# Modulated transformer block with convolution mixers and a gated feed-forward network

A Trainium2 kernel in Tile, and a series of changes to it. Each change is traced through the code, then its result is given.

The kernel keeps activations as 128-partition tiles in two halves of 512 columns and splits nearly every matmul operand into a high and a low part, so that `mm3` forms a product from three matmuls accumulated in PSUM. Large projections run as duals of seven block products in the order of `PRODUCTS`, whose operand sums are made beforehand on VectorE, on GpSimdE or by accumulating DMAs and whose results are read by the evac functions. Most weights follow the order of `plan`: `fetch` loads and splits them ahead, and `next_w` hands them out. Activation operands, two `m1` tiles and `tot` share tag `t`, while the first `ada` tiles and the `u`, `sc` and `cv` tiles share tag `uc`. Tile orders data accesses and slot reuse, and `tc.issue_after` adds issue order between instructions of one engine.

## The inputs

The reference program's inputs, by name, type and shape:

~~~text
x: float32 [1, 1024, 1024]
c: float32 [1, 1024]
w_ada: float32 [1, 1024, 6144]
b_ada: float32 [1, 6144]
norm_mix_g: float32 [1, 1024]
w_in: float32 [1, 1024, 7168]
conv_short_w: float32 [1, 3, 1024]
w_short_out: float32 [1, 1024, 1024]
conv_conf_w: float32 [1, 31, 1024]
conv_conf_b: float32 [1, 1024]
conf_ln_g: float32 [1, 1024]
conf_ln_b: float32 [1, 1024]
w_conf_out: float32 [1, 1024, 1024]
w_o: float32 [1, 1024, 1024]
norm_ffn_g: float32 [1, 1024]
w_ffn_in: float32 [1, 1024, 5632]
w_ffn_out: float32 [1, 2816, 1024]
final_norm_g: float32 [1024]
~~~

## The kernel

This version passes the check below. Parts that the changes do not touch are left out, as marked.

~~~python
from contextlib import ExitStack, contextmanager
import numpy as np
import concourse.bass as bass
import concourse.tile as tile
from concourse import mybir
from concourse._compat import with_exitstack
F32 = mybir.dt.float32
F32R = mybir.dt.float32r
AF = mybir.ActivationFunctionType
ALU = mybir.AluOpType
P = 128
D = 1024
T = 1024
H = 512
KC = D // P
DFF = 2816
FC = DFF // P
SK = 3
CK = 31
EPS = 1e-6
LN_EPS = 1e-5
V_GMIX, V_GFFN, V_GFIN, V_LNG, V_LNB, V_CB = (8 * i for i in range(6))
V_SW = 48
V_CW = V_SW + SK * KC
V_ADA = V_CW + CK * KC
NV = V_ADA + 48
ADA_ORDER = [b for k in range(KC) for b in (8 + k, k)] + list(range(16, 48))
LEAD = 7
GATES = 3
BEGUN = 2
WHOLE = 3
CLOCK = (10, 3, (5,), 9, 4)
KEPT = 3
SECOND = [*range(KC - KEPT, KC), *range(KC - KEPT)]
SQ_PARTS = (4, 2, 2)
X1_AT = 5
SUM_AT = (X1_AT + 1, 1)
AHEAD = 2
S2_AT = (2, 3, 4)
PAIRS = [
# ... lines 41 to 45 left out
CONV_FROM, CONV_DUALS = 1.0, 11.2
NORM_AT = (1, 2)
RSTD_AT = 3
LAG = 2
APART = 3
POOL_LAST = (1, 4, 7)
PRODUCTS = "1265734"
GROUPS = 3, 4, 4
FIRST = [sum(GROUPS[:g]) for g in range(len(GROUPS))]
PIECES = [(0, 512), (512, 256), (768, 256)]
LAST_PRODUCTS = "12674"
FILL = 248
@with_exitstack
def block_kernel(ctx: ExitStack, tc: tile.TileContext, x0, xT, c, vecs, ada, w_first, w_plain, w_duals,
                 w_short, w_conf, w_o, w_fi, w_fo0, w_fo1, outT):
    nc = tc.nc
    def pool(name, bufs, **kw):
        return ctx.enter_context(tc.tile_pool(name=name, bufs=bufs, **kw))
    def open_pool(name, bufs, stack=None, **kw):
        p = tc.tile_pool(name=name, bufs=bufs, reuse_waits="tile", **kw)
        return p, (stack.enter_context(p) if stack else p.__enter__())
    def close(*pools):
        for p, _ in reversed(pools):
            p.__exit__(None, None, None)
# ... lines 70 to 82 left out
    def ps_tile(name):
        return psp.tile([P, H], F32, tag="ps", name=name)
    def ps2_tile(name):
        return ps2p.tile([P, H], F32, tag="ps2", name=name)
    def hl_tile(name, dt=F32R):
        return tp.tile([P, H], dt, tag="t", name=name)
    def s_tile(name, dt=F32):
        return hl_tile(name, dt)
    def g_tile(name):
        return gsp.tile([P, H], F32, tag="gs", name=name)
    def f32(t):
        return t.bitcast(F32)
    halves = (slice(0, H), slice(H, T))
    nc.gpsimd.memset(fill.tile([P, FILL], F32, name="fill"), 0.0)
    vec = cp.tile([P, NV], F32, name="vec")
    cs = cp.tile([P, D], F32, name="cs")
    ones = cp.tile([P, P], F32, name="ones")
    nc.vector.memset(ones, 1.0)
    eps1 = cp.tile([P, 1], F32, name="eps1")
    nc.vector.memset(eps1, EPS)
    eps2 = cp.tile([P, 1], F32, name="eps2")
    nc.vector.memset(eps2, LN_EPS)
    mod = cp.tile([P, 48], F32, name="mod")
    naff1 = cp.tile([P, KC], F32, name="naff1")
    aff2 = cp.tile([P, KC], F32, name="aff2")
    ng = cp.tile([P, V_LNG], F32, name="ng")
    wsum = cp.tile([P, CK // 2 * KC], F32, name="wsum")
    def col(base, k):
        return vec[:, base + k : base + k + 1]
    def modc(i):
        return mod[:, i : i + 1]
    raws = [rawp] * 3 + [rawbp] * 2
    def raw_tile(n=1024, home=None):
        if home is None:
            raws.append(raws.pop(0))
        return (home or raws[-1]).tile([P, 1024], F32, tag="raw", name="raw")[:, :n]
    def load(src, n=1024, home=None):
        raw = raw_tile(n, home)
        with tc.issue_after(x1_load[0]) if x1_load else ExitStack():
            load.ins = nc.sync.dma_start(raw, src).ins
        return raw
    x1_load = []
    pool_los = []
    def weights(src, n=1024, after=(), lo_engine=nc.vector):
        return split_w(load(src, n), n, after, lo_engine)
    def split_w(raw, n, after=(), lo_engine=nc.vector):
        wh = whp.tile([P, 1024], F32R, tag="wh", name="wh")[:, :n]
        wl = wlp.tile([P, 1024], F32R, tag="wl", name="wl")[:, :n]
        with ExitStack() as order:
            for ins in after:
                order.enter_context(tc.issue_after(ins))
            hi = nc.scalar.copy(wh, raw)
            lo = lo_engine.tensor_tensor(wl, raw, f32(wh), ALU.subtract)
        split_w.hi, split_w.lo = hi.ins, lo.ins
        if n == T and lo_engine is nc.gpsimd:
            pool_los.append((hi.ins, lo.ins))
        return wh, wl
    def dual_units(mats, n, early=0, eng=nc.vector):
        a = {}
        def get(*blocks):
            for b in blocks:
                a[b] = load(mats[("11", "12", "21", "22").index(b)], n)
# ... lines 145 to 153 left out
        def begin():
# ... lines 155 to 161 left out
            a["s2"] = s2p.tile([P, T], F32, tag="x1", name="s2")[:, :n]
# ... lines 163 to 165 left out
        def unit_begun(m):
# ... lines 167 to 172 left out
            return split_w(a[{"1": "11", "2": "12", "6": "s2", "5": "s1", "7": "21", "3": "12", "4": "22"}[m]], n, (), eng)
        def unit(m, after=None):
            if "s2" in a:
                return unit_begun(m)
            if early == 2:
                get(*{"1": ("11",), "2": ("12",), "6": ("21", "22", "11"), "3": ("12",), "4": ("22",)}.get(m, ()))
            elif early:
                get(*{"1": ("11",), "2": ("12", "21", "22", "11")}.get(m, ()))
            elif m == "1":
                get("11", "12", "21", "22")
            if m in "12":
                w = split_w(a["1" + m], n, (), eng)
                if eng is nc.gpsimd:
                    sums("13" if m == "1" else "2")
                return w
            if m == "6" and eng is not nc.gpsimd:
                sums("132", after)
            if m == "3":
                eng.tensor_tensor(a["12"], a["12"], a["11"], ALU.add)
            return split_w(a[{"6": "11", "5": "s1", "7": "21", "3": "12", "4": "22"}[m]], n, (), eng)
        return {m: (lambda *after, m=m: unit(m, *after)) for m in PRODUCTS} | {"begin": begin()}
    def apart_units(mats, eng, on_eng=PRODUCTS, after=None):
        a = {}
        def add(out, x, y):
            unit.eng.tensor_tensor(out, x, y, ALU.add)
            return out
        def get(b):
            return load(mats[("11", "12", "21", "22").index(b)])
        def unit(m):
            unit.eng = eng if m in on_eng else nc.gpsimd
            if m in "12":
                raw = get("1" + m)
            elif m == "6":
                for b in ("21", "22", "11"):
                    a[b] = get(b)
                with tc.issue_after(after()) if after else ExitStack():
                    a["s1"] = add(a["22"], a["21"], a["22"])
                    if "6" in on_eng:
                        raw = a["s2"] = add(raw_tile(), a["11"], a["s1"])
                    else:
                        a["s3"] = add(a["21"], a["21"], a["11"])
                        raw = a["s2"] = add(a["11"], a["11"], a["s1"])
            elif m == "7":
                raw = a["s3"] if "s3" in a else add(a["21"], a["21"], a["11"])
            elif m == "3":
                raw = get("12")
                add(raw, raw, a["s2"])
            else:
                raw = a["s1"] if m == "5" else get("22")
            return split_w(raw, 1024, (), unit.eng)
        return {m: (lambda m=m: unit(m)) for m in PRODUCTS}
    def added_units(mats):
        a = {}
        mat = dict(zip(("11", "12", "21", "22"), mats))
        def add(raw, b):
            nc.gpsimd.dma_start(raw, mat[b], accum_op=ALU.add)
            return raw
        def unit(m):
            if m == "6":
                a["s1"] = add(load(mat["22"]), "21")
                raw = a["s2"] = load(mat["11"])
                nc.vector.tensor_tensor(raw, raw, a["s1"], ALU.add)
            elif m == "7":
                raw = add(load(mat["21"]), "11")
            elif m == "3":
                raw = add(a["s2"], "12")
            else:
                raw = a["s1"] if m == "5" else load(mat[{"1": "11", "2": "12", "4": "22"}[m]])
            return split_w(raw, 1024)
        return {m: (lambda m=m: unit(m)) for m in PRODUCTS}
    plan = [None] * KC
    plan += [(w_plain[0], 1024)]
    n_duals = len(PAIRS) // 2
    win_units = [apart_units([w_duals[d, m] for m in range(4)], nc.vector, PRODUCTS if d == 0 else "125" if d == 1 else "12",
                             (lambda: t_split.ins) if d == 1 else None) for d in range(BEGUN + 1)]
    win_units += [dual_units([w_duals[d, m] for m in range(4)], 1024, eng=nc.gpsimd) for d in range(BEGUN + 1, n_duals)]
    win_order = [(BEGUN, m) for m in "12"] + [(d, m) for d in range(BEGUN + 1) for m in PRODUCTS[2:]]
    win_order += [(d, m) for d in range(BEGUN + 1, n_duals) for m in PRODUCTS]
    plan += [win_units[d][m] for d, m in win_order]
    ya_order = [(d, m) for m in "12" for d in range(2)] + [(d, m) for d in range(2) for m in PRODUCTS[2:]]
    ya_units = [added_units([w_short[d, m] for m in range(4)]) for d in range(2)]
    plan += [ya_units[d][m] for d, m in ya_order]
    plan += [(w[k], 1024) for w in (w_conf, w_o) for ks in (range(KC), SECOND[KEPT:]) for k in ks]
    ready = []
    def next_w(ahead=AHEAD):
        fetch(ahead + 1)
        return ready.pop(0)
    def fetch(n):
        while plan and len(ready) < n:
            unit = plan.pop(0)
            ready.append(unit() if callable(unit) else weights(*unit))
    def modulation(i, raw=None):
        if raw is None:
            raw = load(ada[i])
        else:
            nc.sync.dma_start(raw, ada[i])
        modulation_of(i, raw)
    def modulation_of(i, raw):
        b = ADA_ORDER[i]
        nc.vector.tensor_tensor_reduce(
            out=raw, in0=raw, in1=cs, scale=1.0, scalar=col(V_ADA, b),
            op0=ALU.mult, op1=ALU.add, accum_out=modc(b),
        )
    def affine(dst, k, sc, gains, g):
        nc.vector.scalar_tensor_tensor(
            out=dst[:, k : k + 1], in0=modc(sc + k), scalar=1.0, in1=gains[:, g + k : g + k + 1],
            op0=ALU.add, op1=ALU.mult,
        )
    def mm3(outs, wsl, w, xs, first, last, again=False):
        if w[1] is None:
            for ps, x in zip(outs, xs):
                mm3.ins = nc.tensor.matmul(ps, w[0][:, wsl], x, start=first, stop=last, skip_group_check=again).ins
            return
        wh, wl = w[0][:, wsl], w[1][:, wsl]
        for ps, (xh, xl) in zip(outs, xs):
            nc.tensor.matmul(ps, wh, xh, start=first, stop=False, skip_group_check=again)
            nc.tensor.matmul(ps, wh, xl, start=False, stop=False, skip_group_check=again)
        for ps, (xh, _) in zip(outs, xs):
            mm3.ins = nc.tensor.matmul(ps, wl, xh, start=False, stop=last, skip_group_check=again).ins
    def col_block(w, act, hs, name):
        outs = [ps_tile(f"{name}{h}") for h in hs]
        for k in range(KC):
            mm3(outs, slice(k * P, k * P + P), w, [act[k][h] for h in hs], k == 0, k == KC - 1)
        return outs
    def product(banks, m, t, evac=None, between=None, y_tile=ps2_tile, z_tile=ps_tile, onto=""):
        w = next_w()
        b = {"1": "x", "6": "x", "7": "x", "4": "x", "2": "y", "5": "z", "3": "z"}[m]
        n = len(t)
        for p in range(2):
            if (b, p) not in banks:
                banks[b, p] = {"x": ps_tile, "y": y_tile, "z": z_tile}[b](b)
            ps = banks[b, p]
            for k in range(n):
                c0 = (p * n + k) * P
                mm3([ps], slice(c0, c0 + P), w, [t[k]], m in "125" and m not in onto and k == 0, k == n - 1, m in "6734" + onto)
            if evac:
                evac(p, m, ps)
            if between and p == 0:
                between()
    def split(src, tile_of, name):
        hi, lo = tile_of(name + "h", dt=F32R), tile_of(name + "l", dt=F32R)
        nc.scalar.copy(hi, src)
        split.ins = nc.vector.tensor_tensor(lo, src, f32(hi), ALU.subtract).ins
        return hi, lo
    def t_pair(name):
        return hl_tile(name + "h"), hl_tile(name + "l")
    def t_split(src, hi, lo):
        t_split.act = nc.scalar.copy(hi, src).ins
        t_split.ins = nc.vector.tensor_tensor(lo, src, f32(hi), ALU.subtract).ins
    def minus(out, a, b):
        nc.vector.scalar_tensor_tensor(out=out, in0=a, scalar=-1.0, in1=b, op0=ALU.mult, op1=ALU.subtract)
    def rstd_start(ss, eps, name, n=H, tile_of=g_tile):
        r, t = tile_of(name + "r")[:, :n], tile_of(name + "t")[:, :n]
        ss = ss[:, :n]
        act = nc.scalar.activation(r, ss, AF.Abs_reciprocal_sqrt, bias=eps)
        return ss, eps, r, t, act.ins
    def rstd_end(ss, eps, r, t, exp):
        nc.vector.scalar_tensor_tensor(out=t, in0=r, scalar=-0.5, in1=r, op0=ALU.mult, op1=ALU.mult)
        nc.vector.scalar_tensor_tensor(out=t, in0=ss, scalar=eps, in1=t, op0=ALU.add, op1=ALU.mult)
        rstd_end.ins = nc.vector.scalar_tensor_tensor(out=r, in0=t, scalar=1.5, in1=r, op0=ALU.add, op1=ALU.mult).ins
        return r
    def rstd_square(begun):
        ss, eps, r, q, _ = begun
        nc.scalar.activation(q, r, AF.Square, scale=0.5 ** 0.5)
        return ss, r, q
    def rstd_negative(ss, r, q, t=None):
        t = q if t is None else t
        nc.vector.scalar_tensor_tensor(out=t, in0=ss, scalar=EPS, in1=q, op0=ALU.add, op1=ALU.mult)
        nc.vector.scalar_tensor_tensor(out=r, in0=t, scalar=1.5, in1=r, op0=ALU.subtract, op1=ALU.mult)
        return r
    def load_rsqrt(ins):
        with tc.issue_after(ins):
            act = nc.scalar.activation(cp.tile([P, 1], F32, name="rs"), ones[:, :1], AF.Abs_reciprocal_sqrt)
        load_rsqrt.ins = act.ins
    def modulate(src, r, scale, shift, name, begun=None, later=None):
        begin = nc.vector.scalar_tensor_tensor(
            out=src, in0=src if begun is None else begun, scalar=scale, in1=r, op0=ALU.mult, op1=ALU.mult
# ... lines 350 to 366 left out
    def first_w(k):
        w = next_w(min(AHEAD, KC - 1 - k))
        if k >= KC - KEPT:
            kept.append(w)
        return w
    def second_w(i):
        if i < KEPT:
            fetch(i)
            return kept.pop(0)
        return next_w()
    def first_operands(act, n=2):
        return [(second_w(i), act(i)) for i in range(n)]
    def row_blocks(act, n, name, ops, unit, joined=2, half_way=None, whole=LEAD):
        outs = [(ps_tile if o < 6 else ps2_tile)(f"{name}{o}") for o in range(n)]
        ops, first = list(ops), None
# ... lines 382 to 413 left out
    def norm_start(acc, name, n=H, tile_of=g_tile, ss_tile=ps_tile):
        ss = ss_tile("ss")
        acc = acc if isinstance(acc, list) else [acc]
        for t in acc:
            norm_start.ins = nc.tensor.matmul(ss[:, :n], ones, t, start=t is acc[0], stop=t is acc[-1]).ins
        return rstd_start(ss, eps1, name, n, tile_of)
    u = []
    gate_dram = {(b, j): dram.tile([P, T], F32, name=f"gate_{b}{j}") for b in "ab" for j in range(KC)}
    def uc_tile(name, n=T + CK - 1, dt=F32):
        return ucp.tile([P, T + CK - 1], dt, tag="uc", name=name)[:, :n]
    def u_tile(j):
        t = uc_tile(f"u{j}")
        nc.vector.memset(t[:, : CK - 1], 0.0)
        return t
    def gate(b, j, h, ps):
        sig = g_tile("sig")
        nc.scalar.activation(sig, ps, AF.Sigmoid)
        nc.scalar.dma_start(gate_dram[b, j][:, halves[h]], sig)
    def keep_clock(ins, n, src=None, wide=False):
        t = ps2_tile("clock")
        lhs, src = (ones_r[:, :P], ones_r) if wide else (ones, ones if src is None else src[:, :P])
        for _ in range(n):
            with tc.issue_after(ins) if ins else ExitStack():
                ins = nc.tensor.matmul(t[:, : src.shape[-1]], lhs, src, start=True, stop=True).ins
        keep_clock.ins = ins
    hT = [[None, None] for _ in range(KC)]
    crow = diffp.tile([P, T + CK - 1], F32, tag="diff", name="diff")[:1, :D]
# ... lines 441 to 446 left out
    nc.scalar.activation(cp.tile([P, 1], F32, name="si"), ones[:, :1], AF.Silu)
# ... lines 448 to 482 left out
    def lead_w(k):
        if k < WHOLE:
            return load(w_first[k], LEAD * P), None
        w = weights(w_first[k], LEAD * P, modulate.ins[:1])
        if k >= KC - KEPT:
            kept.append(w)
        return w
    def first_x():
        nonlocal rx_0
        ss, r, q = rx_0
        y, t = x[0, 0], s_tile("newton")
        begin = nc.vector.scalar_tensor_tensor(out=y, in0=xin[0], scalar=naff1[:, :1], in1=r, op0=ALU.mult, op1=ALU.mult)
        nc.vector.scalar_tensor_tensor(out=t, in0=ss, scalar=EPS, in1=q, op0=ALU.add, op1=ALU.mult)
        keep_clock(keep_clock.ins, 1, t)
        keep_clock(keep_clock.ins, CLOCK[4], wide=True)
        nc.vector.scalar_tensor_tensor(out=y, in0=t, scalar=1.5, in1=y, op0=ALU.subtract, op1=ALU.mult)
        act = nc.vector.tensor_scalar(y, y, modc(0), None, ALU.add)
        with tc.issue_after(act.ins):
            begin = nc.vector.scalar_tensor_tensor(out=r, in0=t, scalar=1.5, in1=r, op0=ALU.subtract, op1=ALU.mult)
        rx_0 = r
        modulate.ins = begin.ins, act.ins, begin.ins
        return y
    def act_x(k, h=0):
        nonlocal rx_0, rx_1
        if h == 0:
            with ExitStack() as after:
                after.enter_context(tc.issue_after(squares_x.ins[1] if k in (0, X1_AT + 2) else modulate.ins[0]))
                if k == X1_AT + 2:
                    x1_load.append(act_x.last)
                    after.enter_context(tc.issue_after(x1_load[0]))
                for i in range(2 * k, 2 * k + 2):
                    modulation(i, ucp.tile([P, T + CK - 1], F32, tag="uc", name="ada")[:, :D])
            affine(naff1, k, 8, ng, V_GMIX)
            x[k, 0] = s_tile(f"x{k}0")
            if k == 0:
                return first_x()
        whole = h == 0 and k < WHOLE
        with tc.issue_after(los[-2]) if len(los) > 1 else ExitStack():
            hT[k][h] = modulate(x[k, h], rx_1 if h else rx_0, naff1[:, k : k + 1], modc(k),
                                None if whole else f"h{k}{h}", None if h else xin[k], shifts if h else None)
        if h:
            los.append(modulate.ins[2])
            for _ in range(len(shifts) if len(los) == KC else 2 * (len(los) > KEPT + 1)):
                with tc.issue_after(modulate.ins[1]):
                    shifts.pop(0)()
        if h == 0:
            if k == X1_AT:
                for i in range(KC):
                    x[i, 1] = s_tile(f"x{i}1")
                    act_x.last = nc.sync.dma_start(x[i, 1], xT[i, :, halves[1]]).ins
            elif k == X1_AT + 1:
                with tc.issue_after(modulate.ins[2]), tc.issue_after(modulate.ins[1]):
                    rx_1 = squares_x([x[i, 1] for i in range(KC)])
            elif k == X1_AT + 2:
                with tc.issue_after(modulate.ins[2]):
                    rx_1 = rstd_negative(*rx_1)
            if whole:
                return x[k, 0]
        return hT[k][h]
    los, shifts = [], []
    def sum_x1():
        nonlocal rx_1
        with tc.issue_after(mm3.ins), tc.issue_after(modulate.ins[1]):
            rx_1 = rstd_square(norm_start(rx_1, "rx1", ss_tile=ps2_tile))
        return norm_start.ins
    act_x.sum = sum_x1
    def again_w(i):
        if i < KEPT:
            return kept.pop(0)
        return next_w(1 if i < KC - 2 else AHEAD)
    rx_1 = None
    KH = KC // 2
    sc = [None] * KC
    q_dram = {}
    def q_store(j):
        q_dram[j] = dram.tile([P, T], F32, name=f"q{j}")
        nc.sync.dma_start(q_dram[j], sc[j])
    def short_conv(j, p, banks):
        sc[j] = uc_tile(f"sc{j}", T)
        for h, ps in enumerate(banks):
            nc.scalar.activation(ps, p[:, h * H : (h + 1) * H], AF.Copy, scale=col(V_SW, j))
        for h, ps in enumerate(banks):
            for s in range(1, SK):
# ... lines 566 to 568 left out
                )
    reads = []
    def plus(out, ps, b):
        plus.ins = nc.vector.tensor_tensor(out, ps, b, ALU.add).ins
    def times(out, a, b):
        plus.ins = nc.vector.tensor_tensor(out, a, b, ALU.mult).ins
    def minus_times(out, a, b):
        plus.ins = nc.vector.scalar_tensor_tensor(out=out, in0=a, scalar=-1.0, in1=b, op0=ALU.mult, op1=ALU.mult).ins
    late = []
    def run_late(ins):
        with tc.issue_after(ins):
            while late:
                late.pop(0)()
    def win_evac(d, pairs, banks):
        st = [{} for _ in pairs]
# ... lines 584 to 596 left out
        def evac(i, m, ps):
            plus.ins = None
            read(i, m, ps)
            if plus.ins:
                reads.append((d + (2 * PRODUCTS.index(m) + i + 1) / (2 * len(PRODUCTS)), plus.ins))
        def read(i, m, ps):
# ... lines 603 to 618 left out
            elif m == "7":
                z = banks["y", i] if kind == "q" else e["z"]
                plus(z, ps, e["z"])
                if kind == "g":
                    late.append(lambda: nc.scalar.activation(z, z, AF.Sigmoid, scale=-1.0))
                elif kind == "q":
                    minus_times(sc[j + 1][:, halves[1]], z, sc[j + 1][:, halves[1]])
            elif m == "3":
# ... lines 627 to 636 left out
                else:
                    late.append(lambda: nc.scalar.activation(b, b, AF.Sigmoid))
            elif kind == "u":
                nc.scalar.activation(ps, ps, AF.Sigmoid, scale=-1.0)
                times(e["b"][0], ps, e["b"][0])
            elif kind == "p":
                minus_times(e["b"][0], ps, e["b"][0])
                late.append(lambda: short_conv(j, e["p"], [banks["x", p] for p in range(2)]))
            elif kind == "q":
                minus_times(sc[j + 1][:, halves[0]], ps, sc[j + 1][:, halves[0]])
                for n in range(2):
                    q_store(j + n)
            else:
                nc.scalar.activation(e["c"][0], ps, AF.Sigmoid, scale=-1.0)
                late.append(lambda: [nc.scalar.dma_start(gate_dram[g], t) for g, t in zip((j, *rest), e["t"])])
        return evac
    plan[:KC] = [lambda k=k: weights(w_first[k][:, : GATES * P], GATES * P, [modulate.ins[0]]) for k in SECOND[KEPT:]]
    win_banks = [{} for _ in range(BEGUN)]
    begun = [win_evac(d, PAIRS[2 * d : 2 * d + 2], win_banks[d]) for d in range(BEGUN)]
    m1 = diffp.tile([P, T + CK - 1], F32, tag="diff", name="m1")
    m1 = [m1[:, s] for s in halves] + [s_tile("m1") for _ in range(2)]
    def half_way(i, ps):
        with tc.issue_after(modulate.ins[1]):
            nc.scalar.copy(m1[i], ps)
    ops = ()
    for h in range(2):
        lead = row_blocks(act_x if h == 0 else lambda i: act_x(SECOND[i], 1), GATES if h else LEAD, "lead", ops,
                          again_w if h else lead_w, 1 + h, None if h else half_way, GATES)
        if h == 0:
            ops = [(again_w(i), xs) for i, xs in ((i, act_x(SECOND[i], 1)) for i in range(3))]
        if h:
            for k in range(WHOLE):
                with tc.issue_after(modulate.ins[2]):
                    hT[k][0] = split(x[k, 0], hl_tile, f"h{k}0")
        for j, ps in enumerate(lead):
            if j < GATES:
                gate("b", j, h, ps)
            else:
                begun[(j - GATES) // 2]((j - GATES) % 2, "2", ps)
    th = {m: [None] * KH for m in PRODUCTS}
    for k in range(KH):
        (b11, b12), (b21, b22) = ((x[i, 0], x[i, 1]) for i in (k, k + KH))
        th["1"][k], th["2"][k], th["3"][k] = hT[k][0], hT[k + KH][0], hT[k + KH][1]
        nc.vector.tensor_tensor(b11, b11, b12, ALU.subtract)
        t2 = hl_tile("t2", dt=F32)
        minus(t2, b11, b22)
        minus(b21, t2, b21)
        if k == 0:
            nc.vector.tensor_tensor(b12, b22, b12, ALU.subtract)
        th["6"][k] = t_pair("t2")
        t_split(t2, *th["6"][k])
    x1_load.clear()
    for h, ps in enumerate(col_block(next_w(), hT, (0, 1), "gb")):
        gate("b", GATES, h, ps)
    fetch(AHEAD + 1)
    ring = [[ps_tile("bank") for _ in range(2)] for _ in "xyz"]
    for n, banks in enumerate(win_banks):
        banks.update({(b, p): ring[i][p] for b, i in (("x", n), ("z", 1 - n)) for p in range(2)})
    for p in range(2):
        nc.scalar.copy(win_banks[0]["x", p], m1[p])
    for m, i, h in (("5", 0, 0), ("7", 0, 1), ("4", KH, 0)):
        for k in range(KH):
            if m == "7" and k:
                nc.vector.tensor_tensor(x[k, 1], x[k + KH, 1], x[k, 1], ALU.subtract)
            th[m][k] = t_pair("t")
            t_split(x[k + i, h], *th[m][k])
    reads.append((0.0, t_split.ins))
    tq = {m: [None] * KH for m in PRODUCTS}
    b = {}
    def q_load(i, h):
        for k in range(KH):
            b[i, h, k] = g_tile("q01") if (i, h) == (0, 1) else hl_tile(f"q{i}{h}")
            nc.sync.dma_start(f32(b[i, h, k]), q_dram[k + KH * i][:, halves[h]])
    def q_split(m):
        for k in range(KH):
            if m in "123":
                src = lo = b["123".index(m) > 0, m == "3", k]
                hi = hl_tile(f"q{m}h")
            else:
                src = b[m, k]
                hi, lo = t_pair(f"q{m}")
            nc.scalar.copy(hi, f32(src))
            with tc.issue_after(reads[-1][1]):
                nc.vector.tensor_tensor(lo, f32(src), f32(hi), ALU.subtract)
            tq[m][k] = hi, lo
    def q_sum(m):
        for k in range(KH):
            b11, b12, b21, b22 = (f32(b[i, h, k]) if (i, h, k) in b else None for i in range(2) for h in range(2))
            b[m, k] = b[0, 1, k] if m == "7" else hl_tile(f"q{m}", F32)
            with tc.issue_after(reads[-1][1]):
                if m == "7":
                    nc.vector.tensor_tensor(b12, b22, b12, ALU.subtract)
                elif m == "5":
                    nc.vector.tensor_tensor(b[m, k], b11, b12, ALU.subtract)
                elif m == "6":
                    minus(b[m, k], b["5", k], b22)
                else:
                    minus(b[m, k], b["6", k], b21)
    q_steps = [
        lambda: q_load(0, 1), lambda: [q_load(0, 0), q_sum("5")], lambda: [q_load(1, 1), q_split("1")],
        lambda: q_load(1, 0), lambda: q_sum("6"), lambda: [q_sum("4"), q_split("2")], lambda: q_split("6"),
        lambda: [q_split("5"), q_sum("7")], lambda: q_split("7"), lambda: q_split("3"), lambda: q_split("4"),
# ... lines 739 to 742 left out
    cv_dram = [dram.tile([P, T], F32, name=f"cv{j}") for j in range(KC)]
    NE = (T + CK - 1) // 2
    TAPS = CK // 2 * 3 + 2
    def conv_at(j):
        return CONV_FROM + j * CONV_DUALS / KC
    def lo_at(t):
        at = 5 * (t - 1) if t < BEGUN + 1 else 5 * BEGUN + 7 * (t - BEGUN - 1)
        return pool_los[min(int(at) + 5, len(pool_los) - 1)]
    def read_at(t):
        return max((r for r in reads if r[0] <= t), key=lambda r: r[0])[1]
    def conv(j):
        eo = u[j].rearrange("p (n two) -> p n two", two=2)
        ev, od = eo[:, :, 0], eo[:, :, 1]
        diff = diffp.tile([P, T + CK - 1], F32, tag="diff", name="diff")
        d, e = diff[:, :NE], diff[:, NE : 2 * NE - 1]
        with tc.issue_after(read_at(conv_at(j))):
            nc.vector.tensor_tensor(d, ev, od, ALU.subtract)
            nc.vector.tensor_tensor(e, ev[:, 1:], od[:, : NE - 1], ALU.subtract)
        a0, a1 = ps2_tile("c0"), ps2_tile("c1")
        n = 0
        def tap(out, src, s, wt, acc):
            nonlocal n
            n += 1
            with tc.issue_after(read_at(conv_at(j + n / TAPS))):
                tap.ins = nc.vector.scalar_tensor_tensor(
                    out=out, in0=src[:, s : s + H], scalar=wt, in1=acc, op0=ALU.mult, op1=ALU.add
                ).ins
# ... lines 770 to 777 left out
            tap(eo[:, :H, 0] if s == CK // 2 else a0, d, s, col(V_CW + 2 * s * KC, j), a0)
    def add_conv(j):
        hi, lo = lo_at(conv_at(j + 1))
        with tc.issue_after(hi):
            nc.scalar.dma_start(cv_dram[j], u[j][:, :T])
        with tc.issue_after(lo):
            for h in range(2):
                nc.gpsimd.tensor_tensor(tot[h], tot[h], u[j][:, halves[h]], ALU.add)
    cv = []
    tot = [hl_tile(f"tot{h}", dt=F32) for h in range(2)]
    for t in tot:
        nc.gpsimd.memset(t, 0.0)
    def ln_mean():
        mu = []
        for h in range(2):
            mps = ps2_tile("mu")
            nc.tensor.matmul(mps, ones, tot[h], start=True, stop=True)
            mu.append(hl_tile(f"mu{h}", dt=F32))
            nc.scalar.activation(mu[h], mps, AF.Copy, scale=1.0 / D)
        return mu
    sqs = [None, None]
    def ln_square(j):
        cv.append(uc_tile(f"cv{j}", T))
        nc.sync.dma_start(cv[j], cv_dram[j])
        for h in range(2):
            nc.vector.tensor_tensor(cv[j][:, halves[h]], cv[j][:, halves[h]], mu[h], ALU.subtract)
            sq = g_tile("sq")
            nc.scalar.activation(sq, cv[j][:, halves[h]], AF.Square, scale=1.0 / 32.0)
# ... lines 806 to 809 left out
    def ln_rstd(sqs):
        rs = []
        for h in range(2):
            var = ps2_tile("var")
            nc.tensor.matmul(var, ones, sqs[h], start=True, stop=True)
            rs.append(rstd_start(var, eps2, f"rl{h}"))
        return [rstd_end(*r) for r in rs]
    win_banks.append({(b, p): ring[i][p] for b, i in (("x", 2), ("y", 1), ("z", 0)) for p in range(2)})
    win_banks += [{(b, p): ring[(d + i) % 3][p] for i, b in enumerate("xyz") for p in range(2)}
                  for d in range(BEGUN + 1, n_duals)]
    win_evacs = begun + [win_evac(d, PAIRS[2 * d : 2 * d + 2], win_banks[d]) for d in range(BEGUN, n_duals)]
    for d, m in win_order:
        if d == n_duals - 1 and m == PRODUCTS[0]:
            q_steps.pop(0)()
        if d + 1 < BEGUN and m == PRODUCTS[-1]:
            for p in range(2):
                nc.scalar.copy(win_banks[d + 1]["x", p], m1[2 * (d + 1) + p])
        product(win_banks[d], m, th[m], win_evacs[d], onto="2")
        if d == n_duals - 1:
            q_steps.pop(0)()
    while late:
        late.pop(0)()
    zs = {}
    def act_b(k, h):
        z = cv[k][:, halves[h]]
        with ExitStack() as order:
            if len(ma) > 2 * KC:
                order.enter_context(tc.issue_after(ma["ins"]))
            nc.vector.tensor_tensor(z, z, rl[h], ALU.mult)
        nc.scalar.activation(z, z, AF.Silu, bias=col(V_LNB, k), scale=col(V_LNG, k))
        zs[k, h] = split(z, s_tile, "zs")
    def load_b(i):
        loaded.append((i, load(ada[i])))
        if len(loaded) > 1:
            with tc.issue_after(split.ins):
                modulation_of(*loaded.pop(0))
    order_b = [(k, 0) for k in range(KC)] + [(k, 1) for k in SECOND]
    def next_b(i):
        if i + 1 < 2 * KC:
            act_b(*order_b[i + 1])
        load_b(16 + i)
        return zs[order_b[i]]
    for j in range(KC):
        conv(j)
        add_conv(j)
    ma = {}
    loaded = []
    def ya_evac(d, banks):
        st = {}
        def out(i, row, h, op, ps):
            j = 4 * d + 2 * i + row
            ga = g_tile("ga")
            nc.sync.dma_start(ga, gate_dram["a", j][:, halves[h]])
            ma[j, h] = s_tile(f"ma{j}{h}")
            op(ma[j, h], ps, ga)
            ma["ins"] = plus.ins
        def evac(i, m, ps):
            if m == "1":
                if d == 1:
                    banks["y", i] = ps2_tile("y")
                nc.scalar.copy(banks["y", i], ps)
            elif m in "65":
                st[m, i] = s_tile("vz")
                nc.scalar.copy(st[m, i], ps)
            elif m == "2":
                out(i, 0, 0, times, ps)
# ... lines 876 to 888 left out
    for i, (d, m) in enumerate(ya_order):
        product(ya_banks[d], m, tq[m], ya_evacs[d], onto="2")
        if q_steps:
            q_steps.pop(0)()
        if i == 0:
            mu = ln_mean()
# ... lines 895 to 900 left out
    def join(o, h, g):
        nc.vector.tensor_tensor(g, g, ma[o, h], ALU.add)
        mg[o][h] = split(g, hl_tile, f"mg{o}{h}")
# ... lines 904 to 919 left out
    x1_dram = [dram.tile([P, T], F32, name=f"x1_dram{j}") for j in range(KC)]
    def mix(i, h):
# ... lines 922 to 925 left out
        if h == 0:
            x1[j] = ucp.tile([P, T + CK - 1], F32, tag="uc", name=f"x1{j}")[:, :T]
# ... lines 928 to 951 left out
    def norm_2_first():
        r2 = rstd_end(*norm_start(sums[0], "r2"))
        for k in range(KC):
            ts["12"[k // KH]][k % KH] = hl = t_pair(f"h2{k}")
            h2_of(k, 0, r2, hl)
# ... lines 957 to 982 left out
    N_IN = FC // 2
    EARLY = [2, 2, 1] + [0] * (N_IN - 3)
# ... lines 985 to 1020 left out
    def in_tile(d, m):
        if m == "1" or (m == "6" if d == 0 else m == "5" and d > 1):
            return g_tile("g" + m)
        return hl_tile("g" + m, dt=F32) if d == 0 else gip.tile([P, H], F32, tag="g", name="g" + m)
    first_4 = []
    @contextmanager
    def behind(d, *what):
        with ExitStack() as order:
            if d == 0:
                for ins in what:
                    order.enter_context(tc.issue_after(ins))
            yield
    def in_evac(d):
        def evac(p, m, ps):
# ... lines 1035 to 1053 left out
            else:
                t = gip.tile([P, H], F32, tag="g", name="g4")
# ... lines 1056 to 1061 left out
    def store(key, src):
        hid_dram[key] = dram.tile([P, T], F32R, name="hid" + "_".join(map(str, key)))
# ... lines 1064 to 1069 left out
        s = stagep.tile([P, T], F32R, tag="stage", name="stage")
        t_split(src, s[:, :H], s[:, H:])
        nc.gpsimd.dma_start(hid_dram[key], s)
    def hid_set(d):
# ... lines 1074 to 1077 left out
        t2 = gip.tile([P, H], F32, tag="g", name="t2")
# ... lines 1079 to 1089 left out
    def t_load(key):
        hl = t_pair("t")
        for t, s in zip(hl, halves):
            nc.gpsimd.dma_start(t, hid_dram[key][:, s])
        return hl
    to = {}
    def group_load(g, m):
        to[g, m] = [t_load((FIRST[g] + i, m)) for i in range(GROUPS[g])]
# ... lines 1098 to 1108 left out
    def norm_2_start():
        nonlocal r2
        r2 = norm_start(sums[1], "r2", ss_tile=lambda name: ss)
# ... lines 1112 to 1116 left out
    for i, (d, m) in enumerate(in_order[5:]):
# ... lines 1118 to 1130 left out
        if m == PRODUCTS[-1]:
            if 2 <= d < 6:
                with tc.issue_after(in_evac.ins):
                    for b in range(40 + 2 * (d - 2), 42 + 2 * (d - 2)):
                        modulation(b, x1aps[b % 2].tile([P, T], F32, tag="x1", name="ada"))
# ... lines 1136 to 1140 left out
            if d == N_IN - 2:
                close(phase_2.pop())
                x1bp = open_pool("x1b", 3, side="right", stack=ctx)[1]
                x1 = {j: (x1aps[j] if j < 2 else x1bp).tile([P, T], F32, tag="x1", name=f"x1{j}") for j in (0, 1, 4, 5, 2)}
# ... lines 1145 to 1148 left out
    ng2 = cp.tile([P, KC], F32, name="ng2")
    nc.vector.tensor_scalar(ng2, mod[:, 40:48], -1.0, None, ALU.mult)
    def last_loads():
        close(*phase_2)
        x1cp = open_pool("x1c", 3, stack=ctx)[1]
        for j in (3, 6, 7):
            x1[j] = x1cp.tile([P, T], F32, tag="x1", name=f"x1{j}")
            nc.gpsimd.dma_start(x1[j], x1_dram[j])
    def out_evac(d):
        def evac(p, m, ps):
            low = m in "574"
            j = 2 * d + p + 4 * low
            dst = x1[j][:, halves[m in "6537"]]
            nc.vector.scalar_tensor_tensor(
                out=dst, in0=ps, scalar=ng2[:, j : j + 1] if low else modc(40 + j), in1=dst, op0=ALU.mult, op1=ALU.add
            )
        return evac
    def last_units(mats, first):
        a, homes = {}, dict(zip(("11", "12", "21", "22"), (rawp, rawbp, rawp, rawp) if first else (rawap, rawp, rawp, rawp)))
        def add(out, x, y):
            nc.vector.tensor_tensor(out, x, y, ALU.add)
        def unit(m):
            if m == "1":
                for i, (b, home) in enumerate(homes.items()):
                    a[b] = load(mats[i], home=home)
            if m == "6":
                if not first:
                    split_5()
                a["s1"] = raw_tile(home=rawbp)
                add(a["s1"], a["21"], a["22"])
                add(a["21"], a["21"], a["11"])
                add(a["11"], a["11"], a["s1"])
            w = split_w(a[{"1": "11", "2": "12", "6": "11", "7": "21", "4": "22", "5": "s1", "3": "12"}[m]], 1024)
            if m == "6":
                add(a["12"], a["12"], a["11"])
            return w
        return {m: (lambda m=m: unit(m)) for m in PRODUCTS} | {"a": a}
    def split_5():
        for p in range(2):
            w5.append(t_pair("w5"))
            t_split(last[0]["a"]["s1"][:, p * H : (p + 1) * H], *w5[p])
    w5 = []
    FINAL = len(GROUPS) - 1
# ... lines 1192 to 1212 left out
    LAST = len(PIECES) - 1
    def wide_tile(name):
        return hl_tile(name, dt=F32)
    def on_pool(i, j):
        return i < LAST or j in POOL_LAST
# ... lines 1218 to 1266 left out
    def piece_sum(i, j):
        with tc.issue_after(last_evac.ins):
            nc.vector.tensor_tensor(sqs[0], sqs[0], sqs[j], ALU.add)
# ... lines 1270 to 1289 left out
    def piece_norm(i, parts):
        n = PIECES[i][1]
        ss, r, q = (t[:, :n] for t in (ps_tile("ss"), wide_tile("rf"), wide_tile("rq")))
        for part in parts:
            nc.tensor.matmul(ss, ones, part, start=part is parts[0], stop=part is parts[-1])
        rstd_start(ss, eps1, "rf", n, lambda name: r)
        nc.scalar.activation(q, r, AF.Square, scale=0.5 ** 0.5)
        return ss, r, q
    def piece_rstd(i, ss, r, q):
        n = PIECES[i][1]
        t = ps2_tile("rft")[:, :n]
        nc.vector.scalar_tensor_tensor(out=t, in0=ss, scalar=EPS, in1=q, op0=ALU.add, op1=ALU.mult)
        out = ps2_tile("rf")[:, :n] if i == LAST else r
        nc.vector.scalar_tensor_tensor(out=out, in0=t, scalar=1.5, in1=r, op0=ALU.subtract, op1=ALU.mult)
        return out
# ... lines 1305 to 1318 left out
def _chunks(v):
    return v.reshape(-1, P).T
def _cols(w, blocks):
    w = w.reshape(KC, P, -1, P).transpose(2, 1, 0, 3)
    return np.ascontiguousarray(w[blocks]).reshape(len(blocks), P, KC * P)
def _duals(w, rows, ks):
    w = w.reshape(w.shape[0] // P, P, -1, P)
    n = len(rows[0]) // 2
    return np.stack([
        w[list(k)][:, :, list(r)].reshape(len(k), P, n, 2, P).transpose(2, 1, 3, 0, 4).reshape(n, P, -1)
        for r in rows for k in ks
    ], axis=1)
def kernel(**inputs):
# ... lines 1332 to 1348 left out
    def out_duals(g):
        ks = [range(2 * FIRST[g] + n, 2 * (FIRST[g] + GROUPS[g]), 2) for n in range(2)]
        return _duals(w_fo, [range(4), range(4, 8)], ks)
# ... lines 1352 to 1369 left out
    for name, a in arrays.items():
        feeds[f"in_{name}"] = np.ascontiguousarray(a)
        args.append(nc.dram_tensor(f"in_{name}", a.shape, F32, kind="ExternalInput").ap())
    args.append(nc.dram_tensor("outT", (KC, P, T), F32, kind="ExternalOutput").ap())
# ... lines 1374 to 1379 left out
~~~

## The check

Each version is built for the chip and then run in the instruction-level simulator with its race detector on. The run must end, and the outputs must be finite and agree with the reference within bounds. A version can fail by a data race (a PSUM bank conflict among them), a semaphore race, a deadlock, NaN or inf, wrong values, a read of memory that it has not written, or a refusal by the build. The simulator fills memory that was never written with NaN and refuses most reads of bytes that still belong to an earlier tile. Tile gives a tile its slot at its first write; tiles of one tag take their slots in the order in which the code first writes them, while other ready work may be reordered; a deadlock over slots is found when the kernel is built.

## Change 1, to the kernel above

~~~diff
--- before.py
+++ after.py
@@ -211,7 +211,8 @@
                         raw = a["s2"] = add(raw_tile(), a["11"], a["s1"])
                     else:
                         a["s3"] = add(a["21"], a["21"], a["11"])
-                        raw = a["s2"] = add(a["11"], a["11"], a["s1"])
+                        with tc.issue_after(split_w.lo):
+                            raw = a["s2"] = add(a["11"], a["11"], a["s1"])
             elif m == "7":
                 raw = a["s3"] if "s3" in a else add(a["21"], a["21"], a["11"])
             elif m == "3":
@@ -241,7 +242,7 @@
             return split_w(raw, 1024)
         return {m: (lambda m=m: unit(m)) for m in PRODUCTS}
     plan = [None] * KC
-    plan += [(w_plain[0], 1024)]
+    plan += [lambda: weights(w_plain[0], 1024, [modulate.ins[1]])]
     n_duals = len(PAIRS) // 2
     win_units = [apart_units([w_duals[d, m] for m in range(4)], nc.vector, PRODUCTS if d == 0 else "125" if d == 1 else "12",
                              (lambda: t_split.ins) if d == 1 else None) for d in range(BEGUN + 1)]
@@ -311,7 +312,7 @@
                 between()
     def split(src, tile_of, name):
         hi, lo = tile_of(name + "h", dt=F32R), tile_of(name + "l", dt=F32R)
-        nc.scalar.copy(hi, src)
+        split.act = nc.scalar.copy(hi, src).ins
         split.ins = nc.vector.tensor_tensor(lo, src, f32(hi), ALU.subtract).ins
         return hi, lo
     def t_pair(name):
@@ -522,9 +523,6 @@
                                 None if whole else f"h{k}{h}", None if h else xin[k], shifts if h else None)
         if h:
             los.append(modulate.ins[2])
-            for _ in range(len(shifts) if len(los) == KC else 2 * (len(los) > KEPT + 1)):
-                with tc.issue_after(modulate.ins[1]):
-                    shifts.pop(0)()
         if h == 0:
             if k == X1_AT:
                 for i in range(KC):
@@ -668,13 +666,18 @@
             for k in range(WHOLE):
                 with tc.issue_after(modulate.ins[2]):
                     hT[k][0] = split(x[k, 0], hl_tile, f"h{k}0")
+            fetch(AHEAD + 1)
         for j, ps in enumerate(lead):
             if j < GATES:
-                gate("b", j, h, ps)
+                with tc.issue_after(split.act) if h else ExitStack():
+                    gate("b", j, h, ps)
             else:
                 begun[(j - GATES) // 2]((j - GATES) % 2, "2", ps)
     th = {m: [None] * KH for m in PRODUCTS}
     for k in range(KH):
+        with tc.issue_after(modulate.ins[1]):
+            for i in (k, k + KH):
+                shifts[SECOND.index(i)]()
         (b11, b12), (b21, b22) = ((x[i, 0], x[i, 1]) for i in (k, k + KH))
         th["1"][k], th["2"][k], th["3"][k] = hT[k][0], hT[k + KH][0], hT[k + KH][1]
         nc.vector.tensor_tensor(b11, b11, b12, ALU.subtract)
@@ -692,15 +695,16 @@
     ring = [[ps_tile("bank") for _ in range(2)] for _ in "xyz"]
     for n, banks in enumerate(win_banks):
         banks.update({(b, p): ring[i][p] for b, i in (("x", n), ("z", 1 - n)) for p in range(2)})
-    for p in range(2):
-        nc.scalar.copy(win_banks[0]["x", p], m1[p])
-    for m, i, h in (("5", 0, 0), ("7", 0, 1), ("4", KH, 0)):
-        for k in range(KH):
-            if m == "7" and k:
-                nc.vector.tensor_tensor(x[k, 1], x[k + KH, 1], x[k, 1], ALU.subtract)
-            th[m][k] = t_pair("t")
-            t_split(x[k + i, h], *th[m][k])
-    reads.append((0.0, t_split.ins))
+    def more_operands():
+        for p in range(2):
+            nc.scalar.copy(win_banks[0]["x", p], m1[p])
+        for m, i, h in (("5", 0, 0), ("7", 0, 1), ("4", KH, 0)):
+            for k in range(KH):
+                if m == "7" and k:
+                    nc.vector.tensor_tensor(x[k, 1], x[k + KH, 1], x[k, 1], ALU.subtract)
+                th[m][k] = t_pair("t")
+                t_split(x[k + i, h], *th[m][k])
+        reads.append((0.0, t_split.ins))
     tq = {m: [None] * KH for m in PRODUCTS}
     b = {}
     def q_load(i, h):
@@ -784,9 +788,7 @@
             for h in range(2):
                 nc.gpsimd.tensor_tensor(tot[h], tot[h], u[j][:, halves[h]], ALU.add)
     cv = []
-    tot = [hl_tile(f"tot{h}", dt=F32) for h in range(2)]
-    for t in tot:
-        nc.gpsimd.memset(t, 0.0)
+    tot = []
     def ln_mean():
         mu = []
         for h in range(2):
@@ -824,7 +826,14 @@
         if d + 1 < BEGUN and m == PRODUCTS[-1]:
             for p in range(2):
                 nc.scalar.copy(win_banks[d + 1]["x", p], m1[2 * (d + 1) + p])
-        product(win_banks[d], m, th[m], win_evacs[d], onto="2")
+        with tc.issue_after(mm3.ins) if (d, m) == (0, "6") else ExitStack():
+            product(win_banks[d], m, th[m], win_evacs[d], onto="2")
+        if (d, m) == win_order[0]:
+            more_operands()
+        if (d, m) == (0, PRODUCTS[-1]):
+            for h in range(2):
+                tot.append(hl_tile(f"tot{h}", dt=F32))
+                nc.gpsimd.memset(tot[h], 0.0)
         if d == n_duals - 1:
             q_steps.pop(0)()
     while late:
~~~

This change moves the `shifts` calls into the `th` loop, runs the remaining operand splits in `more_operands()` after the first window product, and creates `tot` after product `(0, "4")`. Two things are to be checked: whether tag `t` always has a releasable slot for each tile in the new order of first writes, and whether each `x[k, 1]` has its shift before the operand sums read it.

`th["1"]`, `th["2"]` and `th["3"]` hold 24 halves of tag `t`, `th["6"]` holds 8, and `t_pair` adds 24 for "5", "7" and "4": 56, read again by later duals. The kernel above passes with these 56 and the source `x[7, 0]` live together, so the tag has at least 57 slots.

The pairs for "4" also meet the two `m1` tiles. These are freed by the copies printed before product (0, "4"), into the banks that product "3" used. Products "6", "5", "7" and "3" need only pairs earlier in the tag, so this wait ends and the last pair fits in 57. `tot` stands behind all pairs. It likely gets its slots once the `m1` tiles and `x[7, 0]` are free, and `add_conv` and `ln_mean`, which read `tot`, are traced after the window loop.

`act_x` passes `shifts` to `modulate` eight times for half 1, in the order of `SECOND`. The loop calls `shifts[SECOND.index(i)]()` for `k` and `k + KH`, which covers indices 0 to 7 once each, ahead of that `k`'s sums; Tile orders the accesses to `x[i, 1]`. The new `issue_after` edges name `split_w.lo`, `modulate.ins[1]`, `split.act` and `mm3.ins`, each already traced where it is read, so they point backwards.

Verdict: it passes the check.

Result: the version passed the check.

## Change 2, on top of change 1

This one passes the check and is taken as given; a later change starts from it.

~~~diff
--- before.py
+++ after.py
@@ -211,8 +211,7 @@
                         raw = a["s2"] = add(raw_tile(), a["11"], a["s1"])
                     else:
                         a["s3"] = add(a["21"], a["21"], a["11"])
-                        with tc.issue_after(split_w.lo):
-                            raw = a["s2"] = add(a["11"], a["11"], a["s1"])
+                        raw = a["s2"] = add(a["11"], a["11"], a["s1"])
             elif m == "7":
                 raw = a["s3"] if "s3" in a else add(a["21"], a["21"], a["11"])
             elif m == "3":
@@ -242,7 +241,7 @@
             return split_w(raw, 1024)
         return {m: (lambda m=m: unit(m)) for m in PRODUCTS}
     plan = [None] * KC
-    plan += [lambda: weights(w_plain[0], 1024, [modulate.ins[1]])]
+    plan += [(w_plain[0], 1024)]
     n_duals = len(PAIRS) // 2
     win_units = [apart_units([w_duals[d, m] for m in range(4)], nc.vector, PRODUCTS if d == 0 else "125" if d == 1 else "12",
                              (lambda: t_split.ins) if d == 1 else None) for d in range(BEGUN + 1)]
@@ -547,7 +546,7 @@
     def again_w(i):
         if i < KEPT:
             return kept.pop(0)
-        return next_w(1 if i < KC - 2 else AHEAD)
+        return next_w(1 if i < KC - 1 else 0)
     rx_1 = None
     KH = KC // 2
     sc = [None] * KC
@@ -652,7 +651,8 @@
     win_banks = [{} for _ in range(BEGUN)]
     begun = [win_evac(d, PAIRS[2 * d : 2 * d + 2], win_banks[d]) for d in range(BEGUN)]
     m1 = diffp.tile([P, T + CK - 1], F32, tag="diff", name="m1")
-    m1 = [m1[:, s] for s in halves] + [s_tile("m1") for _ in range(2)]
+    m1_b = uc_tile("m1", T)
+    m1 = [m[:, s] for m in (m1, m1_b) for s in halves]
     def half_way(i, ps):
         with tc.issue_after(modulate.ins[1]):
             nc.scalar.copy(m1[i], ps)
@@ -663,6 +663,7 @@
         if h == 0:
             ops = [(again_w(i), xs) for i, xs in ((i, act_x(SECOND[i], 1)) for i in range(3))]
         if h:
+            fetch(1)
             for k in range(WHOLE):
                 with tc.issue_after(modulate.ins[2]):
                     hT[k][0] = split(x[k, 0], hl_tile, f"h{k}0")
@@ -830,7 +831,6 @@
             product(win_banks[d], m, th[m], win_evacs[d], onto="2")
         if (d, m) == win_order[0]:
             more_operands()
-        if (d, m) == (0, PRODUCTS[-1]):
             for h in range(2):
                 tot.append(hl_tile(f"tot{h}", dt=F32))
                 nc.gpsimd.memset(tot[h], 0.0)
~~~

## Change 3, on top of change 2

~~~diff
--- before.py
+++ after.py
@@ -211,7 +211,8 @@
                         raw = a["s2"] = add(raw_tile(), a["11"], a["s1"])
                     else:
                         a["s3"] = add(a["21"], a["21"], a["11"])
-                        raw = a["s2"] = add(a["11"], a["11"], a["s1"])
+                        with tc.issue_after(split_w.lo):
+                            raw = a["s2"] = add(a["11"], a["11"], a["s1"])
             elif m == "7":
                 raw = a["s3"] if "s3" in a else add(a["21"], a["21"], a["11"])
             elif m == "3":
@@ -241,7 +242,7 @@
             return split_w(raw, 1024)
         return {m: (lambda m=m: unit(m)) for m in PRODUCTS}
     plan = [None] * KC
-    plan += [(w_plain[0], 1024)]
+    plan += [lambda: weights(w_plain[0], 1024, [modulate.ins[1]])]
     n_duals = len(PAIRS) // 2
     win_units = [apart_units([w_duals[d, m] for m in range(4)], nc.vector, PRODUCTS if d == 0 else "125" if d == 1 else "12",
                              (lambda: t_split.ins) if d == 1 else None) for d in range(BEGUN + 1)]
@@ -663,15 +664,12 @@
         if h == 0:
             ops = [(again_w(i), xs) for i, xs in ((i, act_x(SECOND[i], 1)) for i in range(3))]
         if h:
-            fetch(1)
             for k in range(WHOLE):
                 with tc.issue_after(modulate.ins[2]):
                     hT[k][0] = split(x[k, 0], hl_tile, f"h{k}0")
-            fetch(AHEAD + 1)
         for j, ps in enumerate(lead):
             if j < GATES:
-                with tc.issue_after(split.act) if h else ExitStack():
-                    gate("b", j, h, ps)
+                gate("b", j, h, ps)
             else:
                 begun[(j - GATES) // 2]((j - GATES) % 2, "2", ps)
     th = {m: [None] * KH for m in PRODUCTS}
~~~

This change restores two `issue_after` constraints on weight preparation and removes both `fetch` calls around the `hT` splits and the ordering of the second-half gates behind `split.act`. Two things are to be checked: whether the order of instructions and first writes around `hT`, the gates and the `w_plain` weights leaves no cycle of waits, and whether `split_w.lo` and `modulate.ins[1]` name already traced instructions when `fetch` reads them.

`again_w` calls `next_w(1)` for i = 3 to 6 and `next_w(0)` for i = 7, which uses up the five `w_first` entries and leaves `ready` empty. `w_plain` is now traced by `col_block(next_w(), hT, (0, 1), "gb")`, after the `th` loop. Its tiles use tags `raw`, `wh` and `wl`, in the same `plan` order, and it needs nothing from that loop. A `th["6"]` pair that lacks a `t` slot can therefore wait for this block to free `hT[0..3][1]`. The gates lose an ordering edge only; Tile still orders each sigmoid behind the matmuls of its bank.

When `next_w()` runs there, `modulate.ins[1]` belongs to the last `act_x(SECOND[7], 1)`, already traced. `split_w.lo` is read inside unit "6" of duals 1 and 2. For dual 2 it is the gpsimd subtract of (1, "4"), directly before it in `win_order`, and no earlier weight needs the sum. For dual 1 it is the vector subtract of (0, "4"), while the sum runs on gpsimd and gets no edge. Every added edge points backwards.

Verdict: it passes the check.

Result: the version passed the check.

## Change 4, on top of change 1

~~~diff
--- before.py
+++ after.py
@@ -547,7 +547,7 @@
     def again_w(i):
         if i < KEPT:
             return kept.pop(0)
-        return next_w(1 if i < KC - 2 else AHEAD)
+        return next_w(1 if i < KC - 1 else 0)
     rx_1 = None
     KH = KC // 2
     sc = [None] * KC
@@ -663,6 +663,7 @@
         if h == 0:
             ops = [(again_w(i), xs) for i, xs in ((i, act_x(SECOND[i], 1)) for i in range(3))]
         if h:
+            fetch(1)
             for k in range(WHOLE):
                 with tc.issue_after(modulate.ins[2]):
                     hT[k][0] = split(x[k, 0], hl_tile, f"h{k}0")
@@ -675,9 +676,6 @@
                 begun[(j - GATES) // 2]((j - GATES) % 2, "2", ps)
     th = {m: [None] * KH for m in PRODUCTS}
     for k in range(KH):
-        with tc.issue_after(modulate.ins[1]):
-            for i in (k, k + KH):
-                shifts[SECOND.index(i)]()
         (b11, b12), (b21, b22) = ((x[i, 0], x[i, 1]) for i in (k, k + KH))
         th["1"][k], th["2"][k], th["3"][k] = hT[k][0], hT[k + KH][0], hT[k + KH][1]
         nc.vector.tensor_tensor(b11, b11, b12, ALU.subtract)
~~~

This change shortens the prefetch in `again_w`, adds a `fetch(1)` before the `hT` splits, and removes the calls of the `shifts` entries from the `th` loop. Two things are to be checked: whether every `x[k, 1]` contains its shift when the operand sums read it, and whether `ready` holds the right weight at each `next_w` call under the new prefetch depth.

For half 1, `act_x` passes `shifts` as the parameter `later` of `modulate`, so eight calls each leave a deferred shift of `x[k, 1]` in the list. In the version it starts from, `act_x` no longer pops the list, and `shifts[SECOND.index(i)]()` in the `th` loop is what runs the entries, eight in all. The diff deletes that line, and a callable that is not called traces no instruction.

So `b12` lacks `modc(k)` and `b22` lacks `modc(k + KH)`, while `b11` and `b21` from half 0 contain theirs. `b11 - b12` is off by `modc(k)`, `t2 = -b11 - b22` by `modc(k + KH) - modc(k)`, and the operands of "7" and "4" likewise. No wait is missing; the sums read finite, incomplete tiles.

`again_w` takes its five `w_first` weights for i = 3 to 7 and leaves `ready` empty. `fetch(1)` then adds `w_plain` and `fetch(AHEAD + 1)` two window weights, so `col_block` receives `w_plain`. The weights are right, but products "6", "5", "7" and "4" multiply wrong operands, and the outputs differ from the reference.

Verdict: it gives wrong values.

Result: the version gave wrong values.

~~~text
output 0 (1, 1024, 1024): relative error 1.427e-01 (under 2e-2 is asked for); farthest at (0, 870, 142): 1.294800877571106 for -0.9447020292282104
~~~
